# A change to a kernel

A Trainium2 kernel in raw Bass for eight cores. Each change is traced through the code before it is run; then its result is given, and at the end why.

## The inputs

From the reference program:

~~~python
D_MODEL = 2048
BATCH = 1
SEQ = 512
DEPTH = 1
CHUNK = 64
MEM_LEN = 256
D_MIX = D_MODEL
D_A = D_MIX // 2
D_B = D_MIX - D_A
A_HEADS = 8
A_HEAD_DIM = D_A // A_HEADS
SGU_BLOCK = 128
POOL_WINDOWS = (2, 4, 8, 16)
B_GROUPS = len(POOL_WINDOWS)
B_GROUP_DIM = D_B // B_GROUPS
D_IN = 2 * D_A + D_B
XATTN_HEADS = 4
XATTN_HEAD_DIM = D_MODEL // XATTN_HEADS
PEER_HEADS = 8
PEER_N_KEYS = 128
PEER_N_EXPERTS = PEER_N_KEYS * PEER_N_KEYS
PEER_TOPK = 16
PEER_D_KEY = 256
PEER_HALF = PEER_D_KEY // 2
PEER_TOKEN_BLOCK = 128
EPS = 1e-6
kernel_name = "hybrid_sgu_pool_peer_block"
_drawn_inputs = setup_inputs
def setup_inputs(seed: int = 0) -> dict:
    key = jax.random.key(seed)
    ks = jax.random.split(key, 24)
    f32 = jnp.float32
    D = D_MODEL
    def nrm(k, shape, scale):
        return jax.random.normal(k, shape, f32) * scale
    def gain(k, shape):
        return 1.0 + 0.05 * jax.random.normal(k, shape, f32)
    return {
        "x": nrm(ks[0], (BATCH, SEQ, D), 1.0),
        "mem": nrm(ks[1], (BATCH, MEM_LEN, D), 1.0),
        "g_mix": gain(ks[2], (DEPTH, D)),
        "w_in": nrm(ks[3], (DEPTH, D, D_IN), D ** -0.5),
        "sgu_ln_g": gain(ks[4], (DEPTH, D_A)),
        "sgu_ln_b": nrm(ks[5], (DEPTH, D_A), 0.02),
        "sgu_w": nrm(ks[6], (DEPTH, A_HEADS, SGU_BLOCK, SGU_BLOCK), 0.5 * SGU_BLOCK ** -0.5),
        "sgu_b": gain(ks[7], (DEPTH, A_HEADS, SGU_BLOCK)),
        "pool_w": nrm(ks[8], (DEPTH, B_GROUPS, B_GROUP_DIM, B_GROUP_DIM), B_GROUP_DIM ** -0.5),
        "pool_scale": 0.5 + 0.05 * jax.random.normal(ks[9], (DEPTH, D_B), f32),
        "w_out": nrm(ks[10], (DEPTH, D_MIX, D), D_MIX ** -0.5),
        "g_xattn": gain(ks[11], (DEPTH, D)),
        "g_mem": gain(ks[12], (DEPTH, D)),
        "xattn_w_q": nrm(ks[13], (DEPTH, D, D), D ** -0.5),
        "xattn_w_kv": nrm(ks[14], (DEPTH, D, 2 * D), D ** -0.5),
        "xattn_w_o": nrm(ks[15], (DEPTH, D, D), D ** -0.5),
        "g_peer": gain(ks[16], (DEPTH, D)),
        "peer_w_query": nrm(ks[17], (DEPTH, D, PEER_HEADS * PEER_D_KEY), D ** -0.5),
        "peer_sub_keys": nrm(ks[18], (DEPTH, PEER_HEADS, 2, PEER_N_KEYS, PEER_HALF), PEER_HALF ** -0.5),
        "peer_u": nrm(ks[19], (DEPTH, PEER_N_EXPERTS, D), D ** -0.5),
        "peer_v": nrm(ks[20], (DEPTH, PEER_N_EXPERTS, D), 0.7),
        "g_final": gain(ks[21], (D,)),
    }
def setup_inputs(seed=0):
    import zlib
    import numpy as np
    out = dict(_drawn_inputs(seed))
    spreads = {}
    factors = {'sgu_ln_b': 2.915, 'g_xattn': 2.706}
    for name, (base, spread) in spreads.items():
        noise = np.random.default_rng([zlib.crc32(name.encode()), seed]).standard_normal(out[name].shape)
        drawn = base * np.exp(spread * noise) if base else spread * noise
        out[name] = __import__('jax').numpy.asarray(drawn.astype(out[name].dtype))
    for name, factor in factors.items():
        out[name] = (out[name] * factor).astype(out[name].dtype)
    return out
~~~

## The kernel

This version passes the check below. Parts that the changes do not touch are left out, as marked.

~~~python
from contextlib import ExitStack
import concourse.bass as bass
from concourse import mybir
F32 = mybir.dt.float32
U32 = mybir.dt.uint32
ALU = mybir.AluOpType
ACT = mybir.ActivationFunctionType
AX = mybir.AxisListType.X
P = 128
D = 2048
KT = D // P
CORES = 8
SEQ = 512
TOK = SEQ // CORES
WIN = 2 * TOK
M = 256
MT = M // P
DA = 1024
NA = DA // P
XH = 4
HT = KT // XH
PH = 8
PAIRS = PH // 2
NK = 128
TOPK = 16
NE = NK * NK
TILES = PAIRS * TOPK
EPS = 1e-6
SCALE = float(D // XH) ** -0.5
LOWEST = -3.4e38
ONE = 16384
FOUR = 4
SETS = TILES // FOUR
HALF = TILES // 2
COLS = 512
BLOCK = 4
STAGES = (("v", 2, 4), ("pool", 2, 4), ("u", 2, 4), ("out", 4, 4), ("q", 4, 4), ("key", 16, 1),
          ("val", 4, 4), ("o", 4, 4), ("query", 4, 4))
FIRST, GROUPS, UNIT = {}, [], []
# ... lines 40 to 45 left out
N_UNITS = len(UNIT)
ENDS = {last: e for e, (_, _, last) in enumerate(GROUPS)}
FOLD0 = 4
RAW = 15
ZSLOTS = 3
GRAW = 7
SLOTS = ZSLOTS + GRAW + 1
TAIL = 4
C_GMIX, C_GX, C_GMEM, C_GPEER, C_PSC, C_LNG, C_LNB, C_IOTA = 0, 16, 32, 48, 64, 72, 80, 88
C_ID = 104
C_FOLD = C_ID + P
C_DUP = C_FOLD + TOK
C_ONE = C_DUP + P
N_CONST = C_ONE + P
R_WIN, R_OWN, R_N2, R_N3, R_LN, R_FIN = range(6)
def hybrid_block(nc, wts, x_win, mem_f, const, sgu_w, sgu_b, band, pool_w, keys, g_fin, peer_u, peer_v, out):
    KB = 1024
    base = [(nc.sbuf_base + 127) // 128 * 128]
    def region(nbytes):
        at_ = base[0]
        base[0] += (nbytes + 31) // 32 * 32
        return at_
    def at(name, shape, dt, offset):
        return nc.alloc_sbuf_tensor_at(name, shape, dt, offset=offset)
    r_raw = region(RAW * 8 * KB)
    w_raw = at("w_raw", [P, RAW, BLOCK, COLS], F32, r_raw)
    r_a = region(72 * KB)
    xg = at("xg", [P, KT, WIN], F32, r_a)
    x_fm = at("x_fm", [P, KT, WIN], F32, r_a + 8 * KB)
    x_sq = at("x_sq", [P, KT, WIN], F32, r_a + 16 * KB)
    v_tm = at("v_tm", [P, DA], F32, r_a + 24 * KB)
    xp = at("xp", [P, DA], F32, r_a + 28 * KB)
    poolw = at("poolw", [P, NA, 256], F32, r_a + 32 * KB)
    sguw = at("sguw", [P, NA, TOK], F32, r_a + 40 * KB)
    sgub = at("sgub", [P, NA, TOK], F32, r_a + 42 * KB)
    bands = at("bands", [P, 4, TOK], F32, r_a + 44 * KB)
    u_fm = at("u_fm", [P, NA, TOK], F32, r_a + 46 * KB)
    mixed = at("mixed", [P, NA, TOK], F32, r_a + 48 * KB)
    y_pool = at("y_pool", [P, NA, TOK], F32, r_a + 50 * KB)
    yb = at("yb", [P, NA, TOK], F32, r_a + 52 * KB)
    memt = at("memt", [P, MT, D], F32, r_a)
    z = at("z", [P, KT, XH, TOK], F32, r_a + 16 * KB)
    t_fm = at("t_fm", [P, KT, 2, TOK], F32, r_a + 32 * KB)
    mem_sq = at("mem_sq", [P, D], F32, r_a + 40 * KB)
    r_spread = at("r_spread", [P, MT, P], F32, r_a + 48 * KB)
    memf = at("memf", [P, KT, M], F32, r_a + 56 * KB)
    n3 = at("n3", [P, D], F32, r_a)
    res = at("res", [P, 2, COLS], F32, r_a)
    out_sq = at("out_sq", [P, 2, COLS], F32, r_a + 4 * KB)
    gfin = at("gfin", [P, 2, COLS], F32, r_a + 8 * KB)
    z_slots = [at(f"z_slot{n}", [P, D], F32, r_a + off * KB) for n, off in enumerate((16, 24, 48))]
    hgd = at("hgd", [P, KT, 2, TOK], F32, r_a + 32 * KB)
    keyf = at("keyf", [P, 2 * PH, NK], F32, r_a + 56 * KB)
    foldc = at("foldc", [P, PAIRS, TOPK, TOK], F32, r_a + 56 * KB)
    raw_slots = at("raw_slots", [P, GRAW, D], F32, r_raw)
    hgd_slot = at("hgd_slot", [P, D], F32, r_a + 32 * KB)
    oa = at("oa", [P, TILES, P], F32, r_raw + GRAW * 8 * KB)
    oat = at("oat", [P, TILES, P], F32, r_raw + (GRAW + 4) * 8 * KB)
    assert N_UNITS % RAW == 0
    slot = [t[:, :] for t in z_slots] + [raw_slots[:, n] for n in range(GRAW)] + [hgd_slot[:, :]]
    r_top = r_a + 40 * KB
    s_w = at("s_w", [P, 2, NK], F32, r_top)
    s_rest = at("s_rest", [P, 2, NK], F32, r_top + KB)
    cand = at("cand", [P, TOPK, TOPK], F32, r_top + 2 * KB)
    cand_rest = at("cand_rest", [P, TOPK * TOPK], F32, r_top + 3 * KB)
    match = at("match", [P, 2, TOPK, TOPK], F32, r_top + 4 * KB)
    qy = at("qy", [P, 2, 2, TOK], F32, r_top + 6 * KB)
    r_top += 7 * KB
    top_v = at("top_v", [P, 2, TOPK], F32, r_top)
    top_i = at("top_i", [P, 2, TOPK], U32, r_top + 128)
    top_f = at("top_f", [P, 2, TOPK], F32, r_top + 256)
    pos = at("pos", [P, TOPK], U32, r_top + 384)
    pos_ab = at("pos_ab", [P, 2, TOPK], U32, r_top + 448)
    pos_f = at("pos_f", [P, 2, TOPK], F32, r_top + 576)
    r_op = region(8 * KB)
    op = [at("op0", [P, KT, TOK], F32, r_op), at("op1", [P, KT, TOK], F32, r_op + 4 * KB)]
    g_row = at("g_row", [1, D], F32, r_op)
    ob_c2 = at("ob_c2", [P, TOPK, P], F32, r_op)
    h = at("h", [P, KT, TOK], F32, region(4 * KB))
    r_ysb = region(4 * KB)
    ysb = at("ysb", [P, 2, COLS], F32, r_ysb)
    ob = at("ob", [P, 2, FOUR, P], F32, r_ysb)
    r_prob = region(4 * KB)
    prob = at("prob", [P, 2, M], F32, r_prob)
    probT = at("probT", [P, 2, MT, P], F32, r_prob + 2 * KB)
    sq = at("sq", [P, 2, BLOCK, 2, TOK], F32, r_prob)
    dist = at("dist", [P, 2, FOUR, P], F32, r_prob)
    r_r = region(KB)
    r_row = at("r_row", [P, M], F32, r_r)
    tab = at("tab", [P, 2, P], F32, r_r)
    iota = at("iota", [P, P], F32, region(4 * P))
    pcol = at("pcol", [P, 2], F32, region(32))
    r_use = [r_a + 12 * KB]
    def by_use(name, dt=F32, sets=()):
        r_use[0] += 4 * TILES * (2 if sets else 1)
        assert r_use[0] <= r_a + 16 * KB
        return at(name, [P, *sets, TILES], dt, r_use[0] - 4 * TILES * (2 if sets else 1))
    own, both, other, below, twin, kept = [by_use(name) for name in ("own", "both", "other", "below", "twin", "kept")]
    token, expert, dropped, gone, second = [by_use(name) for name in ("token", "expert", "dropped", "gone", "second")]
    token_u, v_idx = by_use("token_u", U32), by_use("v_idx", U32)
    ab = by_use("ab", F32, (2,))
    nab = at("nab", [P, 2, TILES], F32, region(8 * TILES))
    more = at("more", [P, 2, FOUR, TOK], F32, r_prob)
    cst = at("cst", [P, N_CONST], F32, region(4 * N_CONST))
    rst = at("rst", [P, 8], F32, region(32))
    ln_st = at("ln_st", [P, 16], F32, region(64))
    soft = at("soft", [P, 4, 2], F32, region(32))
    best = at("best", [P, PAIRS, TOPK], F32, region(256))
    idx = at("idx", [P, PAIRS, TOPK], U32, region(256))
    gate = at("gate", [P, PAIRS, TOPK], F32, region(256))
    gsum = at("gsum", [P, 3, PAIRS], F32, region(64))
    dots = at("dots", [P, PAIRS, TOPK], F32, region(256))
    coef = at("coef", [P, PAIRS, TOPK], F32, region(256))
    mst = at("mst", [P, MT], F32, region(32))
    fsum = at("fsum", [P, 8], F32, region(32))
    assert base[0] <= nc.sbuf_usable_end, base[0]
    ident = cst[:, C_ID:C_ID + P]
    fold_m = cst[:, C_FOLD:C_FOLD + TOK]
    dup_m = cst[:, C_DUP:C_DUP + P]
    ones = cst[:, C_ONE:C_ONE + P]
    def gains(c, n, shape):
        a = cst[:, c:c + n].rearrange("p (k a) -> p k a", a=1)
        return a.to_broadcast(shape)
    ctx = ExitStack()
    with ctx:
        ps_g = [ctx.enter_context(nc.psum_tensor(f"ps_g{n}", [P, 512], F32)) for n in range(2)]
        ps_t = [ctx.enter_context(nc.psum_tensor(f"ps_t{n}", [P, 512], F32)) for n in range(2)]
        ps_x = [ctx.enter_context(nc.psum_tensor(f"ps_x{n}", [P, 512], F32)) for n in range(3)]
        ps_s = ctx.enter_context(nc.psum_tensor("ps_s", [P, 512], F32))
        def sem(name):
            return ctx.enter_context(nc.semaphore(name))
        w_landed = [sem(f"w_landed{n}") for n in range(RAW)]
        unit_done = sem("unit_done")
        y_ok = sem("y_ok")
        t_ok = sem("t_ok")
        cst_in, mix_in, memf_in, key_in, gfin_in, gfin_ps, gfin_ok = (
            sem("cst_in"), sem("mix_in"), sem("memf_in"), sem("key_in"), sem("gfin_in"), sem("gfin_ps"), sem("gfin_ok"))
        x_in = sem("x_in")
        xg_ok, xsq_ok, h_init = sem("xg_ok"), sem("xsq_ok"), sem("h_init")
        st_ps, ms_ok, rt_ok, r_ok = sem("st_ps"), sem("ms_ok"), sem("rt_ok"), sem("r_ok")
        v_norm, sgu_ps, sgu_y, band_ps, ypool_ok, pool_ps = (
            sem("v_norm"), sem("sgu_ps"), sem("sgu_y"), sem("band_ps"), sem("ypool_ok"), sem("pool_ps"))
        u_ok, mix_ok = sem("u_ok"), sem("mix_ok")
        h_ok, hg_ok, sq_ok, sq_ps = sem("h_ok"), sem("hg_ok"), sem("sq_ok"), sem("sq_ps")
        q_ok, val_ok = sem("q_ok"), sem("val_ok")
        memt_ps, memt_ok, msq_ok, spread_ok, mem_ps, row_ok = (
            sem("memt_ps"), sem("memt_ok"), sem("msq_ok"), sem("spread_ok"), sem("mem_ps"), sem("row_ok"))
        tk_ok = sem("tk_ok")
        sc_ps, mx_ok, ex_ok, pn_ok, pT_ps, pT_ok = (
            sem("sc_ps"), sem("mx_ok"), sem("ex_ok"), sem("pn_ok"), sem("pT_ps"), sem("pT_ok"))
        z_ps, z_ok = sem("z_ps"), sem("z_ok")
        qy_ok, qs_ps, qs_ok = sem("qy_ok"), sem("qs_ps"), sem("qs_ok")
        tm_ps, tm_ok = sem("tm_ps"), sem("tm_ok")
        top_ok, best_ok, idx_ok = sem("top_ok"), sem("best_ok"), sem("idx_ok")
        rows_in = [sem(f"rows_in{n}") for n in range(SLOTS)]
        dot_ok, gate_ok, gelu_ok, add_ok, fc_ok = (
            sem("dot_ok"), sem("gate_ok"), sem("gelu_ok"), sem("add_ok"), sem("fc_ok"))
        iota_ok, nab_ok, dist_ok, oa_ok1, ob_ok, at_ps, oat_ok, ob_used = (
            sem("iota_ok"), sem("nab_ok"), sem("dist_ok"), sem("oa_ok1"), sem("ob_ok"), sem("at_ps"), sem("oat_ok"), sem("ob_used"))
        tab_ok, lk_ps, lk_ok, vix_ok, gone_ok = sem("tab_ok"), sem("lk_ps"), sem("lk_ok"), sem("vix_ok"), sem("gone_ok")
        ob1_ok, cb_ok, cb_used, cd_ok, cd_used, c2_ps, c2_ok = (
            sem("ob1_ok"), sem("cb_ok"), sem("cb_used"), sem("cd_ok"), sem("cd_used"), sem("c2_ps"), sem("c2_ok"))
        fin_ps, fsq_ok, fss_ps, fg_ok, od_ok, oa_ok, o_st, o_st1 = (
            sem("fin_ps"), sem("fsq_ok"), sem("fss_ps"), sem("fg_ok"), sem("od_ok"), sem("oa_ok"), sem("o_st"), sem("o_st1"))
        chain = sem("chain")
        block = ctx.enter_context(nc.Block())
        L_MEM = FIRST["q"] + 3
        L_KEY = [FIRST["key"] + 8 * p + 7 for p in range(2)]
        L_O = FIRST["query"] - 1
        L_QY = [FIRST["query"] + 4 * i + 3 for i in range(PAIRS)]
        def folded(i):
            name, g, _ = GROUPS[FOLD0 + i]
            return {"u": (u_ok, g + 1), "out": (h_ok, g + 1), "q": (q_ok, g + 1), "key": (tk_ok, g + 1),
                    "val": (val_ok, g + 1), "o": (h_ok, 4 + g + 1), "query": (qy_ok, g + 1)}[name]
        @block.sync
        def _(sp):
            def load_unit(u):
                if u >= RAW:
                    sp.wait_ge(unit_done, u - RAW + 1)
                sp.dma_start(w_raw[:, u % RAW].rearrange("p k n -> p (k n)"), wts[u]).then_inc(w_landed[u % RAW], 16)
            sp.dma_start(cst[:, :], const).then_inc(cst_in, 16)
            sp.dma_start(x_fm[:, :, :], x_win).then_inc(x_in, 16)
            for u in range(N_UNITS):
                load_unit(u)
                if u == 8:
                    sp.dma_start(sguw[:, :, :], sgu_w).then_inc(mix_in, 16)
                    sp.dma_start(sgub[:, :, :], sgu_b).then_inc(mix_in, 16)
                    sp.dma_start(bands[:, :, :], band).then_inc(mix_in, 16)
                    sp.dma_start(poolw[:, :, :], pool_w).then_inc(mix_in, 16)
                if u == FIRST["out"] + 4:
                    sp.dma_start(memf[:, :, :], mem_f).then_inc(memf_in, 16)
                if u == FIRST["o"] + 8:
                    sp.wait_ge(sc_ps, 8)
                    sp.dma_start(keyf[:, :, :], keys).then_inc(key_in, 16)
            sp.wait_ge(unit_done, N_UNITS)
            sp.dma_start(g_row[:, :], g_fin).then_inc(gfin_in, 16)
            sp.wait_ge(od_ok, 1)
            sp.wait_ge(oa_ok, 1)
            sp.dma_start(out[:, 0:2 * COLS], res[0:TOK].rearrange("p b n -> p (b n)")).then_inc(o_st, 16)
            sp.wait_ge(o_st, 16)
            sp.wait_ge(o_st1, 16)
        @block.gpsimd
        def _(pool):
            def gather(n):
                j = n % TILES
                i, k = j // TOPK, j % TOPK
                if n < TILES:
                    pool.wait_ge(idx_ok, i + 1)
                else:
                    pool.wait_ge(vix_ok, j // HALF + 1)
                if n < ZSLOTS:
                    pool.wait_ge(unit_done, FIRST["o"])
                elif n < ZSLOTS + GRAW:
                    pool.wait_ge(unit_done, N_UNITS - RAW + n - ZSLOTS + 1)
                elif n < SLOTS:
                    pool.wait_ge(unit_done, N_UNITS)
                if n >= SLOTS:
                    done = n - SLOTS
                    if done < TILES:
                        pool.wait_ge(dot_ok, done + 1)
                    else:
                        pool.wait_ge(add_ok, done - TILES + 1)
                if n < TILES:
                    pool.indirect_dma_start(slot[n % SLOTS], None, peer_u,
                                            bass.IndirectOffsetOnAxis(ap=idx[:, i, k:k + 1], axis=0)
                                            ).then_inc(rows_in[n % SLOTS], 16)
                else:
                    pool.indirect_dma_start(slot[n % SLOTS], None, peer_v,
                                            bass.IndirectOffsetOnAxis(ap=v_idx[:, j:j + 1], axis=0),
                                            bounds_check=NE - 1, oob_is_err=False).then_inc(rows_in[n % SLOTS], 16)
            pool.wait_ge(x_in, 16)
            for c in range(4):
                c4 = slice(4 * c, 4 * c + 4)
                pool.tensor_tensor(x_sq[:, c4], x_fm[:, c4], x_fm[:, c4], ALU.mult).then_inc(xsq_ok, 1)
            pool.tensor_copy(h[:, :, :], x_fm[:, :, TOK:WIN]).then_inc(h_init, 1)
            for n in range(2 * TILES):
                gather(n)
        @block.scalar
        def _(act):
            def root(n, t):
                act.wait_ge(ms_ok, n)
                act.activation(t, t, ACT.Sqrt).then_inc(rt_ok, 1)
            def evacuate(e):
                name, g, last = GROUPS[e]
                act.wait_ge(unit_done, last + 1)
                src = ps_g[e % 2][:, :]
                cols = slice(g * COLS, (g + 1) * COLS)
                if name == "v":
                    act.wait_ge(r_ok, 1)
                    act.activation(v_tm[:, cols], src, ACT.Gelu, scale=rst[:, R_WIN:R_WIN + 1]).then_inc(y_ok, 1)
                    return
                if name == "pool":
                    act.activation(xp[:, cols], src, ACT.Copy, scale=rst[:, R_WIN:R_WIN + 1]).then_inc(y_ok, 1)
                    return
                if e - FOLD0 >= 2:
                    act.wait_ge(t_ok, e - FOLD0 - 1)
                if name == "u" and g == 0:
                    act.wait_ge(r_ok, 2)
                if name == "key" and g == 0:
                    act.wait_ge(r_ok, 3)
                r = {"u": R_OWN, "key": R_N2}.get(name)
                act.activation(ysb[:, e % 2], src, ACT.Copy,
                               scale=1.0 if r is None else rst[:, r:r + 1]).then_inc(y_ok, 1)
            def operand(e):
                name, g, _ = GROUPS[e]
                four = slice(BLOCK * g, BLOCK * g + BLOCK)
                act.wait_ge(t_ok, e - FOLD0 + 1)
                src = ps_t[e % 2][:, 0:BLOCK * TOK].rearrange("p (k t) -> p k t", t=TOK)
                if name == "q":
                    act.activation(op[0][:, four], src, ACT.Copy).then_inc(q_ok, 1)
                else:
                    act.activation(op[1][:, four], src, ACT.Copy).then_inc(val_ok, 1)
            def queries(i, e):
                act.wait_ge(t_ok, e - FOLD0 + 1)
                if i:
                    act.wait_ge(qs_ps, i)
                act.activation(qy[:, :, :, :], ps_t[e % 2][:, 0:BLOCK * TOK].rearrange("p (a s t) -> p s a t", a=2, s=2),
                               ACT.Copy).then_inc(qy_ok, 1)
            def query_scores(i):
                act.wait_ge(qs_ps, i + 1)
                if i == 0:
                    act.wait_ge(r_ok, 5)
                else:
                    act.wait_ge(top_ok, i)
                for a in range(2):
                    half = slice(a * TOK, (a + 1) * TOK)
                    act.activation(s_w[half].rearrange("p s n -> p (s n)"), ps_x[a][half, 0:2 * NK], ACT.Copy,
                                   scale=rst[half, R_N3:R_N3 + 1]).then_inc(qs_ok, 1)
            def gelu_u(g):
                act.wait_ge(t_ok, g + 1)
                act.activation(u_fm[:, BLOCK * g:BLOCK * g + BLOCK],
                               ps_t[g % 2][:, 0:BLOCK * TOK].rearrange("p (k t) -> p k t", t=TOK),
                               ACT.Gelu).then_inc(u_ok, 1)
            def memory_squares(m):
                act.wait_ge(memt_ok, 4 * m + 4)
                if m:
                    act.wait_ge(msq_ok, m)
                act.activation(mem_sq[:, :], memt[:, m], ACT.Square, accum_out=mst[:, m:m + 1]).then_inc(msq_ok, 1)
            def exps(p):
                act.wait_ge(mx_ok, p + 1)
                act.activation(prob[:, p], prob[:, p], ACT.Exp, bias=soft[:, 0, p:p + 1], scale=SCALE,
                               accum_out=soft[:, 1, p:p + 1]).then_inc(ex_ok, 1)
            def prob_copy(p):
                act.wait_ge(pT_ps, p + 1)
                act.activation(probT[:, p], ps_x[1][:, 0:M].rearrange("p (m c) -> p m c", m=MT), ACT.Copy).then_inc(pT_ok, 1)
            def token_major(c):
                act.wait_ge(tm_ps, c + 1)
                cols = slice(c * COLS, c * COLS + COLS)
                act.wait_ge(r_ok, 5)
                act.activation(n3[:, cols], ps_x[2][:, :], ACT.Copy, scale=rst[:, R_N3:R_N3 + 1]).then_inc(tm_ok, 1)
            act.wait_ge(cst_in, 16)
            for u in range(N_UNITS + TAIL):
                if u == 3:
                    root(1, rst[:, R_WIN:R_WIN + 1])
                if u in ENDS:
                    evacuate(ENDS[u])
                if u == 8:
                    root(2, ln_st[:, 13:14])
                if u - 1 in ENDS:
                    e = ENDS[u - 1]
                    if GROUPS[e][0] == "u":
                        gelu_u(GROUPS[e][1])
                    if GROUPS[e][0] in ("q", "val"):
                        operand(e)
                    if GROUPS[e][0] == "query":
                        queries(GROUPS[e][1], e)
                if u == FIRST["out"] + 18:
                    root(3, rst[:, R_N2:R_N2 + 1])
                if u == 16:
                    act.wait_ge(band_ps, 1)
                    act.activation(y_pool[:, :, :], ps_x[1][:, :].rearrange("p (k t) -> p k t", t=TOK),
                                   ACT.Copy).then_inc(ypool_ok, 1)
                for m in range(MT):
                    if u == L_MEM + 4 + 4 * m:
                        memory_squares(m)
                if u == L_MEM + 9:
                    root(4, mst[:, :])
                for p in range(2):
                    if u == L_KEY[p] + 2:
                        exps(p)
                    if u == L_KEY[p] + 3:
                        prob_copy(p)
                if u == L_O + 2:
                    root(5, rst[:, R_N3:R_N3 + 1])
                if 0 <= u - (L_O + 3) < 4:
                    token_major(u - (L_O + 3))
                if u - 2 in ENDS and GROUPS[ENDS[u - 2]][0] == "query":
                    query_scores(GROUPS[ENDS[u - 2]][1])
            def gelu_gate(i):
                act.wait_ge(best_ok, i + 1)
                act.activation(gate[:, i], best[:, i], ACT.Exp, bias=gsum[:, 0, i:i + 1],
                               accum_out=gsum[:, 1, i:i + 1]).then_inc(gate_ok, 1)
                act.wait_ge(dot_ok, TOPK * (i + 1))
                act.activation(coef[:, i], dots[:, i], ACT.Gelu).then_inc(gelu_ok, 1)
            def turned(s):
                act.wait_ge(at_ps, s + 1)
                act.activation(oat[:, FOUR * s:FOUR * s + FOUR], ps_t[s % 2][:, :].rearrange("p (n s) -> p n s", n=FOUR),
                               ACT.Copy).then_inc(oat_ok, 1)
            def one_hots(s):
                uses = range(FOUR * s, FOUR * s + FOUR)
                act.wait_ge(nab_ok, s // (SETS // PAIRS) + 1)
# ... lines 407 to 472 left out
        def _(dve):
            links = [0]
            def link(ins):
                links[0] += 1
                ins.then_inc(chain, 1)
                dve.wait_ge(chain, links[0])
            def mean(t, src, width):
                return dve.tensor_scalar(t, src, 1.0 / width, EPS, ALU.mult, ALU.add).then_inc(ms_ok, 1)
            def inverse(n, t):
                dve.wait_ge(rt_ok, n)
                dve.reciprocal(t, t).then_inc(r_ok, 1)
# ... lines 484 to 506 left out
            def keyed(e):
                _, n, _ = GROUPS[e]
                head, g = n // 4, n % 4
                if head == 2:
                    dve.wait_ge(sc_ps, g + 1)
                dve.wait_ge(t_ok, e - FOLD0 + 1)
                dve.tensor_tensor(t_fm[:, BLOCK * g:BLOCK * g + BLOCK, head % 2],
                                  ps_t[e % 2][:, 0:BLOCK * TOK].rearrange("p (k t) -> p k t", t=TOK),
                                  gains(C_GMEM + BLOCK * g, BLOCK, [P, BLOCK, TOK]), ALU.mult).then_inc(tk_ok, 1)
            def layernorm_stats():
                dve.wait_ge(y_ok, 2)
                dve.bn_stats(ln_st[:, 0:6], v_tm[:, 0:512])
                link(dve.bn_stats(ln_st[:, 6:12], v_tm[:, 512:1024]))
                link(dve.bn_aggr(ln_st[:, 12:14], ln_st[:, 0:12]))
                dve.tensor_scalar(ln_st[:, 13:14], ln_st[:, 13:14], EPS, None, ALU.add).then_inc(ms_ok, 1)
            def layernorm():
                dve.wait_ge(rt_ok, 2)
                link(dve.reciprocal(rst[:, R_LN:R_LN + 1], ln_st[:, 13:14]))
                dve.tensor_scalar(v_tm[:, :], v_tm[:, :], ln_st[:, 12:13], rst[:, R_LN:R_LN + 1],
                                  ALU.subtract, ALU.mult).then_inc(v_norm, 1)
            def gated():
                gained = [P, NA, TOK]
                dve.wait_ge(mix_in, 64)
                dve.wait_ge(sgu_ps, 1)
                link(dve.tensor_tensor(yb[:, :, :], ps_x[2][:, :].rearrange("p (k t) -> p k t", t=TOK),
                                       gains(C_LNB, NA, gained), ALU.mult))
                link(dve.tensor_tensor(yb[:, :, :], yb[:, :, :], sgub[:, :, :], ALU.add))
                dve.wait_ge(sgu_ps, 2)
                link(dve.tensor_tensor(mixed[:, :, :], ps_x[0][:, :].rearrange("p (k t) -> p k t", t=TOK),
                                       gains(C_LNG, NA, gained), ALU.mult))
                dve.tensor_tensor(mixed[:, :, :], mixed[:, :, :], yb[:, :, :], ALU.add).then_inc(sgu_y, 1)
            def maxima(p):
                dve.wait_ge(sc_ps, 4 * p + 4)
                dve.wait_ge(row_ok, 1)
                link(dve.tensor_tensor(prob[:, p], ps_s[:, M:2 * M], r_row[:, :], ALU.mult))
                link(dve.tensor_reduce(soft[:, 0, p:p + 1], prob[:, p], AX, ALU.max))
                dve.tensor_scalar(soft[:, 0, p:p + 1], soft[:, 0, p:p + 1], -SCALE, None, ALU.mult).then_inc(mx_ok, 1)
            def normalised(p):
                dve.wait_ge(ex_ok, p + 1)
                link(dve.reciprocal(soft[:, 2, p:p + 1], soft[:, 1, p:p + 1]))
                dve.scalar_tensor_tensor(prob[:, p], prob[:, p], soft[:, 2, p:p + 1], r_row[:, :],
                                         ALU.mult, ALU.mult).then_inc(pn_ok, 1)
            def attended(p, c):
                dve.wait_ge(z_ps, 4 * p + c + 1)
                dve.tensor_tensor(z[:, 4 * c:4 * c + 4, 2 * p:2 * p + 2],
                                  ps_x[(2 + c) % 3][:, :].rearrange("p (k a t) -> p k a t", k=4, a=2),
                                  cst[:, C_GMEM + 4 * c:C_GMEM + 4 * c + 4].rearrange("p (k a t) -> p k a t", a=1, t=1)
                                  .to_broadcast([P, 4, 2, TOK]), ALU.mult).then_inc(z_ok, 1)
# ... lines 555 to 569 left out
            def best_keys(i):
                dve.wait_ge(qs_ok, 2 * i + 2)
                top16([top_v[:, s] for s in range(2)], [top_i[:, s] for s in range(2)],
                      [s_w[:, s] for s in range(2)], [s_rest[:, s] for s in range(2)])
                dve.sem_inc(top_ok, 1)
            def best_pairs(i):
                dve.tensor_copy(top_f[:, :, :], top_i[:, :, :])
                link(dve.tensor_tensor(cand[:, :, :],
                                       top_v[:, 0].rearrange("p (a b) -> p a b", b=1).to_broadcast([P, TOPK, TOPK]),
                                       top_v[:, 1].rearrange("p (a b) -> p a b", a=1).to_broadcast([P, TOPK, TOPK]), ALU.add))
                flat = cand[:, :, :].rearrange("p a b -> p (a b)")
                top16([best[:, i]], [pos[:, :]], [flat], [cand_rest[:, :]])
                dve.tensor_scalar(gsum[:, 0, i:i + 1], best[:, i, 0:1], -1.0, None, ALU.mult).then_inc(best_ok, 1)
# ... lines 583 to 599 left out
            def numbers():
                for j in range(P // TOPK):
                    last = dve.tensor_scalar(iota[:, TOPK * j:TOPK * (j + 1)], cst[:, C_IOTA:C_IOTA + TOPK], float(TOPK * j), None, ALU.add)
                link(last)
                link(dve.scalar_tensor_tensor(dist[:, 0, 0], ident, 1.0, iota[:, :], ALU.mult, ALU.mult, accum_out=pcol[:, 0:1]))
                link(dve.tensor_scalar(pcol[:, 1:2], pcol[:, 0:1], float(ONE), None, ALU.add))
                link(dve.tensor_scalar(own[:, :], iota[:, 0:TILES], float(P), pcol[:, 1:2], ALU.mult, ALU.add))
                dve.tensor_scalar(below[:, :], own[:, :], -1.0, None, ALU.mult).then_inc(iota_ok, 1)
            def lookup(n):
                at_key = ps_x[n // FOUR % 3][:, n % FOUR * P:n % FOUR * P + P]
                dve.wait_ge(lk_ps, n // FOUR + 1)
                dve.scalar_tensor_tensor(at_key, iota[:, :], ab[:, 1, n:n + 1], at_key, ALU.is_equal, ALU.mult,
                                         accum_out=both[:, n:n + 1]).then_inc(lk_ok, 1)
# ... lines 613 to 627 left out
            dve.wait_ge(x_in, 16)
            for u in range(N_UNITS + TAIL):
                if u < 4:
                    dve.tensor_tensor(xg[:, 4 * u:4 * u + 4], x_fm[:, 4 * u:4 * u + 4],
# ... lines 632 to 668 left out
                    mean(mst[:, :], mst[:, :], D)
                    inverse(4, mst[:, :])
                    dve.wait_ge(r_ok, 4)
                    for m in range(MT):
                        ins = dve.tensor_scalar(r_spread[:, m], ones, mst[:, m:m + 1], None, ALU.mult)
                    ins.then_inc(spread_ok, 1)
                if u == L_MEM + 11:
                    dve.wait_ge(mem_ps, 1)
                    dve.tensor_copy(r_row[:, :], ps_x[0][:, 0:M]).then_inc(row_ok, 1)
                for p in range(2):
                    if u == L_KEY[p] + 2:
                        maxima(p)
                        normalised(p)
                    if 0 <= u - (L_KEY[p] + 4) < 4:
                        attended(p, u - (L_KEY[p] + 4))
                if u == L_O + 2:
                    dve.wait_ge(sq_ps, 8)
                    mean(rst[:, R_N3:R_N3 + 1], ps_s[:, 3:4], D)
                    inverse(5, rst[:, R_N3:R_N3 + 1])
                    numbers()
                for i in range(2):
                    if u == L_QY[i] + 2:
                        best_keys(i)
                        best_pairs(i)
                        expert_numbers(i)
            def coefficients(i):
                dve.wait_ge(gate_ok, i + 1)
                link(dve.reciprocal(gsum[:, 2, i:i + 1], gsum[:, 1, i:i + 1]))
                dve.wait_ge(gelu_ok, i + 1)
                link(dve.scalar_tensor_tensor(coef[:, i], coef[:, i], gsum[:, 2, i:i + 1], gate[:, i], ALU.mult, ALU.mult))
            def split(i):
                u = slice(TOPK * i, TOPK * (i + 1))
                dve.tensor_tensor(gone[:, u], coef[:, i], dropped[:, u], ALU.mult).then_inc(gone_ok, 1)
                dve.wait_ge(gone_ok, i + 1)
                link(dve.tensor_tensor(coef[:, i], coef[:, i], gone[:, u], ALU.subtract))
                link(dve.tensor_tensor(foldc[:, i], fold_m.rearrange("p (k t) -> p k t", k=1).to_broadcast([P, TOPK, TOK]),
                                       coef[:, i].rearrange("p (k t) -> p k t", t=1).to_broadcast([P, TOPK, TOK]),
                                       ALU.mult))
            def gone_sum(n):
                if n >= HALF + TOPK:
                    dve.wait_ge(cd_used, n - HALF - TOPK + 1)
                dve.tensor_scalar(ob_c2[:, n % TOPK], iota[:, :], ab[:, 1, n:n + 1], gone[:, n:n + 1],
                                  ALU.is_equal, ALU.mult).then_inc(cd_ok, 1)
            def seconds(s):
                dve.wait_ge(c2_ps, s + 1)
                uses = range(FOUR * s, FOUR * s + FOUR)
                for n in uses:
                    at_key = ps_x[s % 3][:, n % FOUR * P:n % FOUR * P + P]
                    ins = dve.scalar_tensor_tensor(at_key, iota[:, :], ab[:, 1, n:n + 1], at_key, ALU.is_equal, ALU.mult,
                                                   accum_out=second[:, n:n + 1])
                ins.then_inc(c2_ok, 1)
                dve.wait_ge(c2_ok, s + 1)
                for n in uses:
                    ins = dve.tensor_scalar(more[:, s % 2, n % FOUR], iota[:, 1:TOK + 1], twin[:, n:n + 1], second[:, n:n + 1],
                                            ALU.is_equal, ALU.mult)
                link(ins)
                i, k = FOUR * s // TOPK, FOUR * s % TOPK
                dve.tensor_tensor(foldc[:, i, k:k + FOUR], foldc[:, i, k:k + FOUR], more[:, s % 2], ALU.add).then_inc(fc_ok, 1)
            dve.wait_ge(tm_ok, 4)
            for n in range(TILES):
                i, k = n // TOPK, n % TOPK
                dve.wait_ge(rows_in[n % SLOTS], 16 * (n // SLOTS + 1))
                rows = slot[n % SLOTS]
                dve.scalar_tensor_tensor(rows, rows, 1.0, n3[:, :], ALU.mult, ALU.mult,
                                         accum_out=dots[:, i, k:k + 1]).then_inc(dot_ok, 1)
                if i and k == 12:
                    coefficients(i - 1)
                if 32 <= n < 43:
                    for m in range(3 * (n - 32), min(HALF, 3 * (n - 32) + 3)):
                        lookup(m)
                if n == 43:
                    twins(0)
                    split(0)
                if n == 45:
                    split(1)
                if 43 < n < 60:
                    lookup(HALF + 2 * (n - 44))
                    lookup(HALF + 2 * (n - 44) + 1)
                if n == 60:
                    twins(1)
                    split(2)
                if n in (3, 4, 5):
                    (best_keys, best_pairs, expert_numbers)[n - 3](2)
                if n in (9, 10, 11):
                    (best_keys, best_pairs, expert_numbers)[n - 9](3)
            for n in range(HALF, HALF + TOPK):
                gone_sum(n)
            coefficients(PAIRS - 1)
            split(PAIRS - 1)
            for n in range(HALF + TOPK, TILES):
                gone_sum(n)
            for s in range(SETS):
                seconds(s)
            dve.wait_ge(gfin_ok, 2)
            for b in range(2):
                dve.wait_ge(fsq_ok, b + 1)
                dve.tensor_tensor(res[:, b], ps_g[b][:, :], gfin[:, b], ALU.mult).then_inc(fg_ok, 1)
            dve.wait_ge(fss_ps, 1)
            mean(rst[:, R_FIN:R_FIN + 1], ps_x[0][:, 0:1], D)
            inverse(6, rst[:, R_FIN:R_FIN + 1])
            dve.wait_ge(r_ok, 6)
            dve.wait_ge(fg_ok, 2)
            dve.tensor_scalar(res[:, 0], res[:, 0], rst[:, R_FIN:R_FIN + 1], None, ALU.mult).then_inc(od_ok, 1)
        @block.tensor
        def _(pe):
            def unit(u):
                name, g, j, e = UNIT[u]
                bank, s = ps_g[e % 2], u % RAW
                last = u in ENDS
                if e >= 2 and j == 0:
                    pe.wait_ge(y_ok, e - 1)
                if name == "v" and g == 0:
                    pe.wait_ge(xg_ok, j + 1)
                if name == "out" and g == 0 and j in (0, 2):
                    pe.wait_ge(mix_ok, j // 2 + 1)
                if name == "q" and g == 0:
                    pe.wait_ge(hg_ok, j + 1)
                if name == "key" and g % 4 == 0:
                    pe.wait_ge(q_ok, g // 4 + 1)
                if name == "val" and g % 2 == 0:
                    pe.wait_ge(z_ok, 4 * (g // 2) + j + 1)
                if name == "o" and g == 0:
                    pe.wait_ge(val_ok, j + 1)
                if name == "query" and g == 0:
                    pe.wait_ge(hg_ok, 4 + j + 1)
                pe.wait_ge(w_landed[s], 16 * (u // RAW + 1))
                for n in range(BLOCK):
                    k = BLOCK * j + n
                    w = w_raw[:, s, n]
                    if name in ("v", "pool"):
                        ins = pe.matmul(bank[:, :], xg[:, k], w, start=j == 0 and n == 0, stop=last and n == BLOCK - 1)
                        continue
                    if name == "u":
                        a = xg[:, k, TOK:WIN]
                    elif name == "key":
                        a = op[0][:, BLOCK * (g // 4) + n]
                    elif name == "val":
                        a = z[:, k, g]
                    elif name == "query":
                        a = hgd[:, k, 0]
                    else:
                        a = op[0 if name == "out" else 1][:, k]
                    half = slice(n % 2 * TOK, n % 2 * TOK + TOK)
                    ins = pe.matmul(bank[half, :], a, w, start=j == 0 and n < 2, stop=last and n >= 2)
                ins.then_inc(unit_done, 1)
            def fold(e):
                i = e - FOLD0
                pe.wait_ge(y_ok, e + 1)
                if i >= 2:
                    pe.wait_ge(*folded(i - 2))
                for c in range(BLOCK):
                    ins = pe.matmul(ps_t[e % 2][:, c * TOK:(c + 1) * TOK], ysb[:, e % 2, c * P:(c + 1) * P], fold_m,
                                    start=True, stop=True)
                ins.then_inc(t_ok, 1)
            def square_sums(e):
                name, g, _ = GROUPS[e]
                n = g if name == "out" else 4 + g
                col = 2 if name == "out" else 3
                pe.wait_ge(sq_ok, n + 1)
                for k in range(BLOCK):
                    ins = pe.matmul(ps_s[:, col:col + 1], sq[:, n % 2, k].rearrange("p a t -> p (a t)"), ones[:, 0:1],
                                    start=g == 0 and k == 0, stop=g == 3 and k == BLOCK - 1)
                ins.then_inc(sq_ps, 1)
            def memory_transpose(c):
                if c == 0:
                    pe.wait_ge(memf_in, 16)
                    pe.wait_ge(mix_ok, 1)
                if c >= 3:
                    pe.wait_ge(memt_ok, c - 2)
                m = c // 4
                for n in range(4):
                    ins = pe.transpose(ps_x[c % 3][:, n * P:(n + 1) * P], memf[:, c % 4 * 4 + n, m * P:(m + 1) * P], ident)
                ins.then_inc(memt_ps, 1)
            def scores(p, c):
                pe.wait_ge(tk_ok, 8 * p + 4 + c + 1)
                for k in range(4 * c, 4 * c + 4):
                    ins = pe.matmul(ps_s[:, M:2 * M], t_fm[:, k].rearrange("p a t -> p (a t)"), memf[:, k],
                                    start=k == 0, stop=k == KT - 1)
                ins.then_inc(sc_ps, 1)
            def prob_transpose(p):
                pe.wait_ge(pn_ok, p + 1)
                for m in range(MT):
                    ins = pe.transpose(ps_x[1][:, m * P:(m + 1) * P], prob[:, p, m * P:(m + 1) * P], ident)
                ins.then_inc(pT_ps, 1)
            def attend(p, c):
                pe.wait_ge(pT_ok, p + 1)
                if c == 0 and p == 0:
                    pe.wait_ge(memt_ok, 8)
                if c == 3:
                    pe.wait_ge(z_ok, 4 * p + 1)
                for n in range(4):
                    k = 4 * c + n
                    for m in range(MT):
                        ins = pe.matmul(ps_x[(2 + c) % 3][:, n * P:(n + 1) * P], memt[:, m, k * P:(k + 1) * P], probT[:, p, m],
                                        start=m == 0, stop=m == MT - 1)
                ins.then_inc(z_ps, 1)
            def token_major(c):
                if c:
                    pe.wait_ge(tm_ok, c)
                for n in range(4):
                    k = 4 * c + n
                    ins = pe.transpose(ps_x[2][:, n * P:(n + 1) * P], hgd[:, k].rearrange("p a t -> p (a t)"), ident)
                ins.then_inc(tm_ps, 1)
            def key_scores(i):
                pe.wait_ge(qy_ok, i + 1)
                if i:
                    pe.wait_ge(qs_ok, 2 * i)
                else:
                    pe.wait_ge(key_in, 16)
                for a in range(2):
                    for s in range(2):
                        ins = pe.matmul(ps_x[a][:, s * NK:(s + 1) * NK], qy[:, s].rearrange("p a t -> p (a t)"),
                                        keyf[:, 2 * (2 * i + a) + s], start=True, stop=True)
                ins.then_inc(qs_ps, 1)
            pe.wait_ge(cst_in, 16)
            for u in range(N_UNITS + TAIL):
                if u < N_UNITS:
                    unit(u)
                if u == 2:
                    pe.wait_ge(xsq_ok, 4)
                    for k in range(KT):
                        ins = pe.matmul(ps_s[:, 0:1], x_sq[:, k], ones[:, 0:1], start=k == 0, stop=k == KT - 1)
                    ins.then_inc(st_ps, 1)
                if u == 4:
                    pe.wait_ge(r_ok, 1)
                    pe.matmul(ps_s[:, 1:2], dup_m, rst[:, R_WIN:R_WIN + 1], start=True, stop=True).then_inc(st_ps, 1)
                if u - 1 in ENDS and ENDS[u - 1] >= FOLD0:
                    fold(ENDS[u - 1])
                if u - 2 in ENDS and GROUPS[ENDS[u - 2]][0] in ("out", "o"):
                    square_sums(ENDS[u - 2])
                if u == 11:
                    pe.wait_ge(mix_in, 64)
                    pe.matmul(ps_x[2][:, :], ones, sguw[:, :, :].rearrange("p k t -> p (k t)"),
                              start=True, stop=True).then_inc(sgu_ps, 1)
                    pe.wait_ge(v_norm, 1)
                    for k in range(NA):
                        ins = pe.matmul(ps_x[0][:, k * TOK:(k + 1) * TOK], v_tm[:, k * P:(k + 1) * P], sguw[:, k],
                                        start=True, stop=True)
                    ins.then_inc(sgu_ps, 1)
                if u == 16:
                    pe.wait_ge(y_ok, 4)
                    for k in range(NA):
                        ins = pe.matmul(ps_x[1][:, k * TOK:(k + 1) * TOK], xp[:, k * P:(k + 1) * P], bands[:, k // 2],
                                        start=True, stop=True)
                    ins.then_inc(band_ps, 1)
                if u == 17:
                    pe.wait_ge(ypool_ok, 1)
                    pe.wait_ge(sgu_y, 1)
                    for k in range(NA):
                        for c in range(2):
                            ins = pe.matmul(ps_x[2][:, k * TOK:(k + 1) * TOK],
# ... lines 920 to 968 left out
            def lookups(s):
                if s >= 3:
                    pe.wait_ge(lk_ok, FOUR * (s - 2))
                for n in range(FOUR * s, FOUR * s + FOUR):
                    ins = pe.matmul(ps_x[s % 3][:, n % FOUR * P:n % FOUR * P + P], oat[:, n], tab[:, 0], start=True, stop=True)
                ins.then_inc(lk_ps, 1)
            def gone_table(i):
                for n in range(TOPK * i, TOPK * (i + 1)):
                    if n < HALF:
                        pe.wait_ge(cb_ok, n + 1)
                        b, used = ob[:, n // FOUR % 2, n % FOUR], cb_used
                    else:
                        pe.wait_ge(cd_ok, n - HALF + 1)
                        b, used = ob_c2[:, n % TOPK], cd_used
                    pe.matmul(ps_t[0][:, 0:P], oa[:, n], b, start=n == 0, stop=n == TILES - 1).then_inc(used, 1)
            def second_lookups(s):
                if s >= 3:
                    pe.wait_ge(c2_ok, s - 2)
                for n in range(FOUR * s, FOUR * s + FOUR):
                    ins = pe.matmul(ps_x[s % 3][:, n % FOUR * P:n % FOUR * P + P], oat[:, n], tab[:, 1], start=True, stop=True)
                ins.then_inc(c2_ps, 1)
# ... lines 990 to 1026 left out
def kernel(x, mem, g_mix, w_in, sgu_ln_g, sgu_ln_b, sgu_w, sgu_b, pool_w, pool_scale, w_out,
# ... lines 1028 to 1032 left out
    def arr(a):
        return np.asarray(a)
    def units(w):
        k, n = w.shape[0] // (BLOCK * P), w.shape[1] // COLS
        return w.reshape(k, BLOCK, P, n, COLS).transpose(3, 0, 2, 1, 4).reshape(n * k, P, BLOCK * COLS)
    def cols(v):
        return v.reshape(-1, P).T
    w_i, w_kv, w_o = arr(w_in)[0], arr(xattn_w_kv)[0], arr(w_out)[0]
    w = np.empty((N_UNITS, P, BLOCK * COLS), np.float32)
    w[FIRST["v"]:FIRST["pool"]] = units(w_i[:, DA:2 * DA])
    w[FIRST["pool"]:FIRST["u"]] = units(w_i[:, 2 * DA:])
    w[FIRST["u"]:FIRST["out"]] = units(w_i[:, :DA])
    w[FIRST["out"]:FIRST["q"]] = units(np.concatenate([w_o[DA:], w_o[:DA]], axis=0))
# ... lines 1046 to 1097 left out
    ins = [nc.dram_tensor(name, maps[0][name].shape, F32, kind="ExternalInput").ap() for name in order]
    out = nc.dram_tensor("out", (TOK, D), F32, kind="ExternalOutput").ap()
# ... lines 1100 to 1103 left out
~~~

## The check

Each version is built for the chip and then run in the instruction-level simulator with its race detector on. The run must end, and the outputs must be finite and agree with the reference within bounds. A version can fail by a data race, a semaphore race, a deadlock, NaN or inf, wrong values, a read of memory that it has not written, or a refusal by the build. The simulator fills memory that was never written with NaN and refuses most reads of bytes that still belong to an earlier tile.

## Change 1, to the kernel above

~~~diff
--- before.py
+++ after.py
@@ -174,7 +174,7 @@
         ps_s = ctx.enter_context(nc.psum_tensor("ps_s", [P, 512], F32))
         def sem(name):
             return ctx.enter_context(nc.semaphore(name))
-        w_landed = [sem(f"w_landed{n}") for n in range(RAW)]
+        w_landed = [[sem(f"w_landed{by}_{n}") for n in range(RAW)] for by in ("sp", "pool")]
         unit_done = sem("unit_done")
         y_ok = sem("y_ok")
         t_ok = sem("t_ok")
@@ -222,11 +222,12 @@
             def load_unit(u):
                 if u >= RAW:
                     sp.wait_ge(unit_done, u - RAW + 1)
-                sp.dma_start(w_raw[:, u % RAW].rearrange("p k n -> p (k n)"), wts[u]).then_inc(w_landed[u % RAW], 16)
+                sp.dma_start(w_raw[:, u % RAW].rearrange("p k n -> p (k n)"), wts[u]).then_inc(w_landed[0][u % RAW], 16)
             sp.dma_start(cst[:, :], const).then_inc(cst_in, 16)
             sp.dma_start(x_fm[:, :, :], x_win).then_inc(x_in, 16)
             for u in range(N_UNITS):
-                load_unit(u)
+                if u % 2 == 0:
+                    load_unit(u)
                 if u == 8:
                     sp.dma_start(sguw[:, :, :], sgu_w).then_inc(mix_in, 16)
                     sp.dma_start(sgub[:, :, :], sgu_b).then_inc(mix_in, 16)
@@ -273,11 +274,20 @@
                     pool.indirect_dma_start(slot[n % SLOTS], None, peer_v,
                                             bass.IndirectOffsetOnAxis(ap=v_idx[:, j:j + 1], axis=0),
                                             bounds_check=NE - 1, oob_is_err=False).then_inc(rows_in[n % SLOTS], 16)
+            def load_unit(u):
+                if u >= RAW:
+                    pool.wait_ge(unit_done, u - RAW + 1)
+                pool.dma_start(w_raw[:, u % RAW].rearrange("p k n -> p (k n)"), wts[u]).then_inc(w_landed[1][u % RAW], 16)
+            for u in range(1, RAW, 2):
+                load_unit(u)
             pool.wait_ge(x_in, 16)
             for c in range(4):
                 c4 = slice(4 * c, 4 * c + 4)
                 pool.tensor_tensor(x_sq[:, c4], x_fm[:, c4], x_fm[:, c4], ALU.mult).then_inc(xsq_ok, 1)
             pool.tensor_copy(h[:, :, :], x_fm[:, :, TOK:WIN]).then_inc(h_init, 1)
+            for u in range(RAW + RAW % 2, N_UNITS):
+                if u % 2:
+                    load_unit(u)
             for n in range(2 * TILES):
                 gather(n)
         @block.scalar
@@ -791,7 +801,7 @@
                     pe.wait_ge(val_ok, j + 1)
                 if name == "query" and g == 0:
                     pe.wait_ge(hg_ok, 4 + j + 1)
-                pe.wait_ge(w_landed[s], 16 * (u // RAW + 1))
+                pe.wait_ge(w_landed[u % 2][s], 16 * (u // RAW // 2 + 1))
                 for n in range(BLOCK):
                     k = BLOCK * j + n
                     w = w_raw[:, s, n]
~~~

### Trace

1. Hunks in the diff's order.
 - Semaphores: `w_landed` becomes two lists of RAW = 15, indexed `[by][slot]`, by 0 for SP and 1 for Pool.
 - SP's `load_unit` increments `w_landed[0][u % RAW]`, and is called only for even u.
 - Pool gains its own `load_unit` on `w_landed[1][...]`, a first loop `range(1, RAW, 2)` before `x_in`, and a second loop `range(RAW + RAW % 2, N_UNITS)` over odd u after `h_init`.
 - PE's wait in `unit` becomes `pe.wait_ge(w_landed[u % 2][s], 16 * (u // RAW // 2 + 1))`.
 - Buffers touched: `w_raw` slots only. No PSUM bank is touched.

2. Constants. STAGES multiply out to 8, 8, 8, 16, 16, 16, 16, 16, 16, which is 120 units if UNIT lists one entry per (group, block). The lines that fill UNIT are left out, but the passing `assert N_UNITS % RAW == 0` agrees with 120 = 8 × 15. Firsts are v 0, pool 8, u 16, out 24, q 40, key 56, val 72, o 88, query 104.

3. Semaphore supply. The old printed list comes to 115: 15 for `w_landed`, 11 for `rows_in`, and 89 single names. The change adds 15, giving 130. The Trainium skill's overview gives 256 hardware semaphores per NeuronCore; some of these are reserved. The names `w_landedsp_0` and `w_landedpool_0` do not collide. The space closes.

4. Operand legality of the Pool load. `pool.dma_start(w_raw[:, u % RAW]..., wts[u])` is a plain F32 copy from DRAM to SBUF, with the same access patterns SP used. Pool issues software-generated DMAs, and no cast or transpose is involved. Legal.

5. PE's new count. Does `16 * (u // RAW // 2 + 1)` match the loads on that semaphore? Slot s receives units s, s+15, s+30, and so on. RAW is odd, so parity alternates with the trip t = u // 15.
 - Slot 0: units 0, 30, 60, 90 are even and belong to SP; units 15, 45, 75, 105 are odd and belong to Pool.
 - Unit 0 has t = 0 and asks 16; unit 30 has t = 2 and asks 32; unit 15 has t = 1 and asks 16; unit 45 has t = 3 and asks 32; unit 105 has t = 7 and asks 64.
 - Slot 1: unit 1 is Pool's and asks 16, unit 16 is SP's and asks 16, unit 31 is Pool's with t = 2 and asks 32.
 
 The formula is right, provided that every odd unit is loaded by Pool and every even one by SP.

6. Coverage on SP. The loop runs u = 0..119 and `if u % 2 == 0` loads 0, 2, 4, ..., 118. The tests `u == 8`, `u == FIRST["out"] + 4` and `u == FIRST["o"] + 8` stay outside that `if`, so the other loads still go out. All 60 even units are covered.

7. Coverage on Pool, first loop. `range(1, RAW, 2)` is `range(1, 15, 2)`: 1, 3, 5, 7, 9, 11, 13. Seven loads, none of which waits because u < RAW.

8. Coverage on Pool, second loop. `RAW + RAW % 2` is 15 + 1 = 16. With u from 16 to 119 and `if u % 2`, the loads are 17, 19, 21, ..., 119. Is unit 15 in either list? The first loop stops below 15, and the second starts at 16. SP skips it as odd. Unit 15 is therefore issued by no engine. Rounding RAW up to an even start skips exactly the odd unit that equals RAW.

9. What PE does at unit 15. PE runs u = 0..14 with loads present. At u = 15, s = 0, the wait is `w_landed[1][0] >= 16 * (15 // 15 // 2 + 1)` = 16 * (0 + 1) = 16. The only increments of `w_landed[1][0]` come from Pool units u with u % 15 = 0 and u odd: 15, 45, 75, 105. With 15 missing, the first is 45.

10. Can unit 45's load release PE? Pool's `load_unit(45)` first waits `unit_done >= 45 - 15 + 1` = 31. PE has completed units 0..14, so `unit_done` tops out at 15. Pool reaches unit 29, which asks 15, and then unit 31, which asks 17, and stops there. It never gets to 45. SP proceeds through unit 28, which asks 14, and stops at unit 30, which asks 16. PE needs Pool, Pool needs PE, and SP needs PE. No other printed line increments these semaphores.

11. Does PE reach unit 15, or does something fail earlier? At u = 2 PE waits `xsq_ok >= 4`; Pool computes these after seven unwaited loads and `x_in`, which SP issues before its weight loop. At u = 11 `mix_in >= 64` comes from SP at u = 8, before any wait there, since SP's first weight wait is at unit 16 with `unit_done >= 2`. `v_norm` follows from the v evacuations, `r_ok`, `rt_ok` and the layernorm, whose placement in the DVE loop is partly left out but is not altered. Nothing in that path changed its waits.

12. Data races before the stop. Pool's units 1 to 13 write distinct untouched slots. Unit 17 goes to slot 2 after `unit_done >= 3`, so unit 2's matmuls have completed. Unit 29 goes to slot 14 after `unit_done >= 15`. SP's unit 16 goes to slot 1 after `unit_done >= 2`. On reuse, each slot's previous reader is finished. SP and Pool never write the same slot for the same unit, and each counter has one issuing engine.

13. A semaphore race on `w_landed`? The Trainium skill's DMA page warns that two DMAs in flight sharing one semaphore can fill each other's counts. Here units on one counter are 30 apart, and the later is issued only after `unit_done` passes the unit 15 before it, which itself follows the earlier one. The reached loads use each counter at most once, so that hazard does not arise.

14. Gathers. Pool's `gather` loop now sits behind all odd loads, and is never reached. `idx_ok` and `vix_ok` are later than the stop, so they add no earlier fault. The stale content of slot 0 (unit 0's weights) is not read for unit 15, because PE does not get past its wait.

15. Weighing. One fault was found: odd unit 15 is loaded by neither engine, and PE's wait for 16 on `w_landed[1][0]` cannot be met, since the next increment needs `unit_done` 31 while it is held at 15. This is certain on every schedule and comes before any output. The forecast is a hang among PE, Pool and SP.

Verdict before the run: it deadlocks (chance of passing: 2 in 100).

### Result

The version deadlocked.

~~~text
DeadlockException: Deadlock detected!
simulate(): machine quiescent with 24 timeline(s) still parked — deadlock:
  Core 0: PE waits for PL, PL waits for PE.
  Core 0: PE is stuck at I-2887 (Matmult, kernel.py:809): w_landedpool_0 (Sem115) is 0 and must be >= 16. PL I-313 (DMACopy, kernel.py:280) would add 16, but comes 7 instructions after I-299, where PL is stuck; 2 more instructions would add to it.
  Core 0: PL is stuck at I-299 (DMACopy, kernel.py:280): unit_done (Sem130) is 15 and must be >= 17. PE I-2890 (Matmult, kernel.py:809) would add 1, but comes 3 instructions after I-2887, where PE is stuck; 104 more instructions would add to it.
  Core 0: DVE is stuck at I-1819 (TensorTensor, kernel.py:657): pool_ps (
~~~

## Trying a fix

Steps 8 to 10 found this: `w_landedpool_0` is 0 on PE's line, where 16 is needed for unit 15, and `unit_done` is 15 on Pool's line, where 17 is needed for unit 31. The DVE line is cut. Pool's second loop must include unit 15.

~~~diff
--- before.py
+++ after.py
@@ -286,5 +286,5 @@
                 pool.tensor_tensor(x_sq[:, c4], x_fm[:, c4], x_fm[:, c4], ALU.mult).then_inc(xsq_ok, 1)
             pool.tensor_copy(h[:, :, :], x_fm[:, :, TOK:WIN]).then_inc(h_init, 1)
-            for u in range(RAW + RAW % 2, N_UNITS):
+            for u in range(RAW, N_UNITS):
                 if u % 2:
                     load_unit(u)
~~~

Pool now loads 15, 17, ..., 119 after 1 to 13, so all 60 odd units are issued and slot 0's Pool counter gets 16 from unit 15 and 32 from unit 45. Unit 15 waits for `unit_done` 1, after unit 0's last read. Unit 45 waits for 31, which follows PE's wait for unit 15. The remaining risk is a later fault the stop hid, such as the gathers now queued behind unit 119; their waits still come from work that needs no gather. Chance of passing: 92 in 100.

The patched version passed the check.

The run confirms that the patched version passes the check; it was not run on a chip. The patch cures the fault and gives up nothing of the split. The forecast's "their waits still come from work that needs no gather" is false: from `n >= SLOTS` on, a gather waits for `dot_ok` or `add_ok`, and `dot_ok` counts DVE's work on rows of earlier gathers. The printed DVE loop also calls `expert_numbers(2)` and `expert_numbers(3)` at `n` 5 and 11, after waits on `rows_in`. The lines that raise `idx_ok` and `vix_ok` are left out, so what the forecast takes for granted about those waits rests on lines not printed.

## Why change 1 failed

Rule, from the code: PE's `pe.wait_ge(w_landed[u % 2][s], 16 * (u // RAW // 2 + 1))` needs every odd unit to be loaded by Pool. Before the change SP's loop called `load_unit(u)` for every `u`, so no seam existed at which a unit could be lost. Change 1's two Pool loops stop at 13 and resume at 17, so no engine issues unit 15.

A chip would be harmed too: the code never supplies the count, and the Trainium skill's page on debugging hangs lists unsatisfiable semaphore waits as a cause of hangs (not run).

The trace in hindsight. The forecast before the run was right, and steps 8 to 10 decided it. The "2 more instructions" in PE's line of the message agree with units 75 and 105.

Step 2 rested on left-out `UNIT` lines and step 11 on left-out DVE lines. The result settles both as far as needed: PE did reach unit 15, and the 104 further `unit_done` increments are units 16 to 119, which confirms 120 units. The patched version's pass bears out step 5's formula for PE's count once unit 15 is loaded.

To carry over. When one load loop is divided between two engines by parity and then into a first and a later range, list the units at the seam and check that each is issued exactly once, above all when the range bound is odd.
